# Modulated transformer block: state-space, convolution, Fourier and window-attention mixers, then squared-ReLU feed-forward

A Trainium2 kernel in Tile, and a series of changes to it. Each change is traced through the code, then its result is given.

The kernel normalises and modulates the input, projects it, and feeds several mixers: a bidirectional state-space scan, a gated convolution, a Fourier mix and windowed attention, followed by a squared-ReLU feed-forward part. The state-space part runs eight blocks of `GB = 2` groups. `ssm_setup` and `ssm_tables` of block `b + 1` are issued before `ssm_main` of block `b`, so coefficients, Toeplitz tiles and weights rotate through tagged slots. In `ssm_main`, PE forms chunk inputs in PSUM, the vector and GPSIMD engines rotate them by sine and cosine tables, `V.tensor_tensor_scan` runs the recurrence with forward states on partitions 0 to 63 and backward states on 64 to 127, and PE accumulates the output in `py`. Tracked accesses to each tile, in code order, supply the semaphore waits between the engines.

## The inputs

The reference program's inputs, by name, type and shape:

~~~text
x: float32 [1, 1024, 1024]
c: float32 [1, 1024]
ctx: float32 [1, 256, 1024]
c_ctx: float32 [1024]
w_mod: float32 [1, 1024, 6144]
b_mod: float32 [1, 6144]
g_norm_mix: float32 [1, 1024]
w_in: float32 [1, 1024, 1792]
conv_w_dw: float32 [1, 31, 256]
conv_b_dw: float32 [1, 256]
conv_ln_g: float32 [1, 256]
conv_ln_b: float32 [1, 256]
conv_w_pw: float32 [1, 256, 256]
conv_b_pw: float32 [1, 256]
fnet_w: float32 [1, 256, 256]
fnet_b: float32 [1, 256]
na_rpb: float32 [1, 4, 15, 31]
ssm_a_re: float32 [1, 2, 16, 64]
ssm_a_im: float32 [1, 2, 16, 64]
ssm_log_dt: float32 [1, 2, 16]
ssm_b_re: float32 [1, 2, 16, 64, 16]
ssm_b_im: float32 [1, 2, 16, 64, 16]
ssm_c_re: float32 [1, 2, 16, 16, 64]
ssm_c_im: float32 [1, 2, 16, 16, 64]
ssm_d: float32 [1, 256]
ssm_w_glu: float32 [1, 256, 512]
ssm_b_glu: float32 [1, 512]
g_group: float32 [1, 1024]
w_out: float32 [1, 1024, 1024]
b_out: float32 [1, 1024]
g_norm_mlp: float32 [1, 1024]
w_ff1: float32 [1, 1024, 4096]
b_ff1: float32 [1, 4096]
w_ff2: float32 [1, 4096, 1024]
b_ff2: float32 [1, 1024]
g_final: float32 [1024]
~~~

## The kernel

This version passes the check below. Parts that the changes do not touch are left out, as marked.

~~~python
from contextlib import ExitStack
import numpy as np
import concourse.bass as bass
import concourse.tile as tile
from concourse import mybir
F32 = mybir.dt.float32
F32R = mybir.dt.float32r
I32 = mybir.dt.int32
AF = mybir.ActivationFunctionType
ALU = mybir.AluOpType
AX = mybir.AxisListType
PSUM = bass.MemoryType.PSUM
DRAM = bass.MemoryType.DRAM
P = 128
T = 1024
H = 512
TC = 256
EPS = 1e-6
MAGIC = 12582912.0
TWO_PI = 6.2831845
PI_ = 3.14159225
NQ = 190
COLS = {}
_n = 0
for _name, _w in (("b_mod", 48), ("g_mix", 8), ("g_mlp", 8), ("b_out", 8),
# ... lines 26 to 30 left out
NCOLS = _n
CST = {}
_n = 0
for _name, _w in (("ident", 128), ("bdc", 128), ("bds", 128), ("nidx", NQ), ("sel", 2), ("idk", 16),
                  ("rowm", 24), ("colm", 96)):
    CST[_name] = (_n, _w)
    _n += _w
NCST = _n
def ap(t, off, pat):
    return bass.AP(tensor=t.tensor, offset=t.offset + off, ap=[list(p) for p in pat])
def body(tc, A, out, dbg=None):
    nc = tc.nc
    V, S, G, PE, SP = nc.vector, nc.scalar, nc.gpsimd, nc.tensor, nc.sync
    dbg = dbg or {}
    X1 = 0
    SQ1 = V
    NG, NS, NM, NF, NA = False, False, True, False, True
    es = ExitStack()
    def open_pool(name, side=None, space=None, stack=None):
        kw = dict(name=name, bufs=1)
        if space is not None:
            kw["space"] = space
        if side is not None:
            kw["side"] = side
        if space is not DRAM:
            kw["reuse_waits"] = "tile"
        return (stack or es).enter_context(tc.tile_pool(**kw))
    def tap(name, src):
        if name in dbg:
            SP.dma_start(dbg[name], src)
    const = open_pool("const", "left")
    low = ExitStack()
# ... lines 63 to 69 left out
    def psum_phase(**tags):
        if cur:
            cur["stack"].close()
        cur["stack"] = ExitStack()
        cur["pool"] = open_pool("psum", space=PSUM, stack=cur["stack"])
        cur["tags"] = tags
    def ps_tile(tag, name, n=512):
        return cur["pool"].tile([P, n], F32, name=name, tag=tag, bufs=cur["tags"][tag])
    def mm_tile(name="mm"):
        return ps_tile("mm", name)
    def at_tile(name="at"):
        return ps_tile("at", name)
    def st_tile(name="st"):
        return ps_tile("st", name)
    psum_phase(mm=2, at=2, st=2, gv=1, gn=1)
    cols = clow.tile([P, NCOLS - 40], F32, name="cols")
    SP.dma_start(cols, A["cols"][:, 0:NCOLS - 40])
    colf = const.tile([P, 40], F32, name="colf")
    ident = const.tile([P, P], F32, name="ident")
    cst = clow.tile([P, NCST - P], F32, name="cst")
    def C(name, i=0, n=1):
        o, w = COLS[name]
        return cols[:, o + i:o + i + n]
    def CF(name, i=0, n=1):
        o, w = COLS[name]
        return colf[:, o - NCOLS + 40 + i:o - NCOLS + 40 + i + n]
    def K(name):
        o, w = CST[name]
        return cst[:, o - P:o - P + w]
    inv256 = clow.tile([P, P], F32, name="inv256")
    V.memset(inv256, 1.0 / 256)
    invc = const.tile([P, 2], F32, name="invc")
    V.memset(invc[:, 0:1], 1.0 / 1024)
    V.memset(invc[:, 1:2], 1.0 / 256)
    epsc = const.tile([P, 1], F32, name="epsc")
    V.memset(epsc, EPS)
    mod = clow.tile([P, 6, 8, 2], F32, name="mod")
    gsc = clow.tile([P, 8, 2], F32, name="gsc")
    gsc2 = clow.tile([P, 8], F32, name="gsc2")
    gb2 = clow.tile([P, 8], F32, name="gb2")
    sT = clow.tile([P, 8, 32], F32, name="sT")
    V.memset(sT, 0.0)
    cc = C("cc", 0, 16)
    cth = clow.tile([P, 16], F32, name="cth")
# ... lines 114 to 116 left out
    def gemv(pool, wm, n, place, pt=None):
        pg = (pt or st_tile)("pg")
        for k in range(8):
            q = k % 4
            PE.matmul(pg[32 * q:32 * q + 32, :n], sT[:, k, :], wm(k), start=k < 4, stop=k >= 4,
                      skip_group_check=True)
        rows = pool.tile([P, n], F32, name="gv_rows", tag="gv_rows", bufs=2)
        S.copy(rows, pg[:, :n])
        pc = (pt or st_tile)("pc")
        for b in range(n // P):
            PE.matmul(pc[:, 2 * b:2 * b + 2], rows[:, b * P:(b + 1) * P], K("sel"), start=True, stop=True)
        for b in range(n // P):
            place(b, pc[:, 2 * b:2 * b + 2])
    def set_mod(t, k, src):
        V.tensor_scalar(mod[:, t, k, :src.shape[-1]], src, 0.5, C("b_mod", t * 8 + k), ALU.mult, ALU.add)
    def rsqrt(pool, src, n, scale=1.0):
        rt = lambda name, dt=F32: pool.tile([P, 4], dt, name=name, tag=name, bufs=2)[:, :n]
        x, f, t, g = rt("rx"), rt("rf"), rt("rt"), rt("rg", I32)
        V.tensor_scalar(x, src, scale, EPS, ALU.mult, ALU.add)
        V.tensor_copy(f, x.bitcast(I32))
        V.tensor_scalar(f, f, -0.5, 1597463007.0, ALU.mult, ALU.add)
# ... lines 138 to 144 left out
        return f
    def rstd_col(pool, pt, acc, n, wi, newton=True):
        nb = n // P
        pa = pt("pa")
        for b in range(nb):
            PE.matmul(pa[:, b:b + 1], acc[:, b * P:(b + 1) * P], invc[:, wi:wi + 1], start=True, stop=True)
        if not newton:
            sd = pool.tile([P, 4], F32, name="sd", tag="sd", bufs=2)
            S.activation(sd[:, :nb], pa[:, :nb], AF.Sqrt, bias=epsc)
            rc = pool.tile([P, 4], F32, name="rc", tag="rc", bufs=2)
            V.reciprocal(rc[:, :nb], sd[:, :nb])
            return rc
        return rsqrt(pool, pa[:, :nb], nb)
    def rstd_row(pt, rc, n):
        pb = pt("pb")
        for b in range(n // P):
            PE.matmul(pb[:, b * P:(b + 1) * P], rc[:, b:b + 1].to_broadcast([P, P]), ident, start=True, stop=True)
        return pb
    def rstd_bc(pool, acc, n, wi, pt, newton=True):
        return rstd_row(pt, rstd_col(pool, pt, acc, n, wi, newton), n)
    def sumsq(pool, xs, n, eng=V):
        acc = pool.tile([P, n], F32, name="acc", tag="sqa", bufs=2)
        for k in range(8):
            if k == 0:
                S.activation(acc, xs[k], AF.Square)
            else:
                sq = pool.tile([P, n], F32, name="sq", tag="nt", bufs=3)
                S.activation(sq, xs[k], AF.Square)
                eng.tensor_tensor(acc, acc, sq, ALU.add)
        return acc
    def normchunk(pool, x, n, g, sh, pb, name, tag, hpool):
        t = pool.tile([P, n], F32, name="nt", tag="nt", bufs=3)
        V.scalar_tensor_tensor(t, x, g, pb[:, :n], ALU.mult, ALU.mult)
        nb = 32 if tag == "h" else 16
        hi = hpool.tile([P, n], F32R, name=name + "h", tag=tag, bufs=nb)
        S.activation(hi, t, AF.Identity, bias=sh)
        lo = hpool.tile([P, n], F32R, name=name + "l", tag=tag, bufs=nb)
        cur["norm"] = V.scalar_tensor_tensor(lo, t, sh, hi.bitcast(F32), ALU.add, ALU.subtract).ins
        return hi, lo
    def modnorm(pool, acc, xs, n, gcol, scol, name, tag, hpool, order=range(8), pt=None):
        pb = rstd_bc(pool, acc, n, 0, pt or at_tile, NM)
        hl_ = {k: normchunk(pool, xs[k], n, gcol(k), scol(k), pb, name, tag, hpool) for k in order}
        return [hl_[k][0] for k in range(8)], [hl_[k][1] for k in range(8)]
    def load_w(src, lo_eng=None, name="w"):
        raw = wts.tile([P, 8, P], F32, name="wraw", tag="wraw", bufs=3)
        SP.dma_start(raw, src)
        hi = wts.tile([P, 8, P], F32R, name="whi", tag="whi", bufs=3)
        S.activation(hi, raw, AF.Copy)
        lo = wts.tile([P, 8, P], F32R, name="wlo", tag="wlo", bufs=3)
        (lo_eng or G).tensor_tensor(lo, raw, hi.bitcast(F32), ALU.subtract)
        return hi, lo
    def mm3(o, pairs):
        n = len(pairs)
        for i, (sh, sl, mh, ml) in enumerate(pairs):
            PE.matmul(o, sh, mh, start=i == 0, stop=False)
            PE.matmul(o, sh, ml, start=False, stop=False)
            PE.matmul(o, sl, mh, start=False, stop=i == n - 1)
    def split(dst_hi, dst_lo, src, lo_eng=None):
        S.activation(dst_hi, src, AF.Copy)
        (lo_eng or G).tensor_tensor(dst_lo, src, dst_hi.bitcast(F32), ALU.subtract)
    def group_norm_d(pool, g, src, dst):
        sq = [pool.tile([P, H], F32, name="gsq", tag="gsq", bufs=2) for _ in range(2)]
        for m in range(2):
            S.activation(sq[m], src[m], AF.Square)
        V.tensor_tensor(sq[0], sq[0], sq[1], ALU.add)
        rs = rstd_bc(pool, sq[0], H, 1, lambda name: ps_tile("gn", name), NG)
        for m in range(2):
            V.scalar_tensor_tensor(src[m], src[m], C("g_group", 2 * g + m), rs, ALU.mult, ALU.mult)
            SP.dma_start(dst[m], src[m])
    q_d = dram.tile([256, T], F32, name="q_d")
    KW = T + 2 * TC
    k_d = dram.tile([256, KW], F32, name="k_d")
    v_d = dram.tile([T, 256], F32, name="v_d")
    vc_d = dram.tile([TC, 256], F32, name="vc_d")
    u_d = dram.tile([2, P, T], F32, name="u_d")
    us_d = dram.tile([256, 8, 160], F32, name="us_d")
    kb = dram.tile([16, 16, 15, 16], F32, name="kb")
    ys_d = dram.tile([256, 8, P], F32, name="ys_d")
    yg_d = dram.tile([2, 2, P, T], F32, name="yg_d")
# ... lines 224 to 226 left out
    def load_x(hf):
        x = [p1.tile([P, 2, H], F32, name="x", tag="x", bufs=8) for _ in range(4)]
        for q in range(4):
            SP.dma_start(x[q], A["xT"][:, 2 * q:2 * q + 2, hf * H:(hf + 1) * H])
        xt.append([x[k // 2][:, k % 2, :] for k in range(8)])
    hh, hl = [[], []], [[], []]
    def norm_x(hf, pb, k):
        a_, b_ = normchunk(p1, xt[hf][k], H, gsc[:, k, 0:1], mod[:, 0, k, 0:1], pb, "x", "h", hp)
        hh[hf].append(a_)
        hl[hf].append(b_)
    FIRST = (12, 13, 8)
    cw = {}
    def load_wm(k):
        r = [p1.tile([P, 4, 256], F32, name="wm", tag="wm", bufs=3),
             wts.tile([P, 4, 256], F32, name="wm", tag="wraw", bufs=3)]
        for q in range(2):
            SP.dma_start(r[q], A["wmodA"][k][:, 4 * q:4 * q + 4, :])
        return lambda k_: r[k_ // 4][:, k_ % 4, :]
    pbs = []
    def add_rstd(hf):
        pbs.append(sumsq(p1, xt[hf], H, (V, SQ1)[hf]))
        S.copy(pbs[hf], rstd_bc(p1, pbs[hf], H, 0, (mm_tile, at_tile)[hf], NS))
    load_x(0)
    SP.dma_start(ident, A["cst"][:, 0:P])
    for k in range(8):
        wm = load_wm(k)
        if k == 0:
            SP.dma_start(cst, A["cst"][:, P:])
            add_rstd(0)
        gemv(p1, wm, 256, lambda b, src, k=k: set_mod(b, k, src))
        V.tensor_scalar(gsc[:, k, :], mod[:, 1, k, :], 1.0, C("g_mix", k), ALU.add, ALU.mult)
        if k < 3:
# ... lines 259 to 271 left out
    MODS = 16
    def mods(n):
        for _ in range(n):
            i, rows = mod_state
            if i < MODS:
                wm = wts.tile([P, 8, P], F32, name="wmB", tag="wraw", bufs=3)
# ... lines 278 to 292 left out
            if i < MODS:
                mod_state[0], mod_state[1] = i + 1, gv.tile([P, P], F32, name="gv_rows", tag="gv_rows", bufs=2)
                S.copy(mod_state[1], pg)
    def x_steps(w, hf, done, tag="mm"):
        o = ps_tile(tag, "mm")
        for k in range(8):
            for i, (a_, b_) in enumerate(((w[0], hh), (w[0], hl), (w[1], hh))):
                PE.matmul(o, a_[:, k, :], b_[hf][k], start=k == 0 and i == 0, stop=k == 7 and i == 2)
                yield
        done(o)
    def x_tile(w, hf, tag="mm"):
        r = []
        for _ in x_steps(w, hf, r.append, tag):
            pass
        return r[0]
    def e2_tile(name):
        return xp.tile([P, H], F32, name=name, tag="e2", bufs=4)
    def ev_ssm(m, hf, o):
        t = e2_tile("pS").rearrange("p (j c) -> p j c", j=8)
        S.copy(t[:, ::-1, :], o.rearrange("p (c j) -> p j c", j=8))
        S.dma_start(us_d[m * P:(m + 1) * P, :, 32 + hf * 64:96 + hf * 64], t)
    def ev_k(ti, hf, o):
        t = e2_tile("kt")
        S.copy(t, o)
        S.dma_start(k_d[(ti - 8) * P:(ti - 7) * P, TC + hf * H:TC + (hf + 1) * H], t)
    def ev_q(ti, hf, o):
        t = qt_[ti][:, hf * H:(hf + 1) * H]
        S.copy(t.rearrange("p (j r c) -> p j r c", j=4, c=16), o.rearrange("p (r j c) -> p j r c", j=4, c=16))
        S.dma_start(q_d[(ti - 6) * P:(ti - 5) * P, hf * H:(hf + 1) * H], t)
    def ev_u(ti, hf, o):
        t = e2_tile("ut")
        S.copy(t, o)
        S.dma_start(u_d[ti - 4, :, hf * H:(hf + 1) * H], t)
    SP.dma_start(colf, A["cols"][:, NCOLS - 40:])
    ctt = []
    for k in range(8):
        ctt.append(xp.tile([P, TC], F32, name="ctt", tag="hc", bufs=16))
# ... lines 330 to 341 left out
    def c_tile(w):
        o = mm_tile()
        mm3(o[:, :TC], [(w[0][:, k, :], w[1][:, k, :], ch[k], cl[k]) for k in range(8)])
        return o
    for m in range(2):
        o = c_tile(cw[12 + m])
        pC = xp.tile([P, 8, 32], F32, name="pC", tag="pC", bufs=1)
        S.copy(pC[:, ::-1, :], o[:, :TC].rearrange("p (c j) -> p j c", j=8))
        S.dma_start(us_d[m * P:(m + 1) * P, :, 0:32], pC)
    def k_ctx(ti):
        o = c_tile(cw[ti])
        kc = xp.tile([P, TC], F32, name="kc", tag="pC", bufs=1)
        S.copy(kc, o[:, :TC])
        for c0 in (0, TC + T):
            S.dma_start(k_d[(ti - 8) * P:(ti - 7) * P, c0:c0 + TC], kc)
# ... lines 357 to 362 left out
    def tn(name, pool=None):
        return (pool or tp).tile([P, 16], F32, name="t_" + name)
    E_ = G
# ... lines 366 to 368 left out
    def expparts(x, pre):
# ... lines 370 to 379 left out
        ni = tp.tile([P, 16], I32, name="t_" + pre + "i")
# ... lines 381 to 383 left out
    def tt(o, a, b, op, eng=None):
        (eng or E_).tensor_tensor(o, a, b, op)
        return o
# ... lines 387 to 396 left out
    def frac(x):
        E_.tensor_scalar(kk, x, MAGIC, MAGIC, ALU.add, ALU.subtract)
        tt(x, x, kk, ALU.subtract)
# ... lines 400 to 410 left out
    pw_r = tp.tile([P, 10, 16], F32, name="pw_r")
    pw_i = tp.tile([P, 10, 16], F32, name="pw_i")
# ... lines 413 to 423 left out
    tt(iv, iv, t0, ALU.add)
    V.reciprocal(iv, iv)
    tt(zr, mr, are, ALU.mult)
    tt(t0, mi, aim, ALU.mult)
# ... lines 428 to 433 left out
    def cmul(orr, oi, ar_, ai_, br_, bi_, shape, tg, eng, neg_i=False):
        def tmp_():
            if shape is None:
                return sp.tile([P, 2, 160], F32, name="cm", tag="ss", bufs=4).rearrange(
                    "p a b -> p (a b)")[:, :256].rearrange("p (a b) -> p a b", a=16)
            return tp.tile(shape, F32, name="cm", tag=tg, bufs=2)
# ... lines 440 to 445 left out
        if neg_i:
            V.scalar_tensor_tensor(oi, oi, -1.0, t2, ALU.mult, ALU.subtract)
        else:
            eng.tensor_tensor(oi, oi, t2, ALU.add)
    def powstep(lo, n, base):
        bc = lambda t: t[:, base, None, :].to_broadcast([P, n, 16])
        cmul(pw_r[:, lo:lo + n, :], pw_i[:, lo:lo + n, :], bc(pw_r), bc(pw_i),
             pw_r[:, lo - base:lo - base + n, :], pw_i[:, lo - base:lo - base + n, :], [P, n, 16], f"pt{n}", E_)
    powstep(2, 1, 1)
    powstep(3, 2, 2)
    powstep(5, 4, 4)
    powstep(9, 1, 8)
    pa_r = sp.tile([P, 10, 16], F32, name="pa_r")
    pa_i = sp.tile([P, 10, 16], F32, name="pa_i")
    pb_r = sp.tile([P, 8, 16], F32, name="pb_r")
    pb_i = sp.tile([P, 8, 16], F32, name="pb_i")
    for dst, src in ((pa_r, pw_r), (pa_i, pw_i)):
        V.tensor_copy(dst[0:64], src[0:64])
        V.tensor_copy(dst[64:128], src[64:128, ::-1, :])
    for dst, src in ((pb_r, pw_r), (pb_i, pw_i)):
        V.tensor_copy(dst[0:64], src[0:64, 0:8, :])
        V.tensor_copy(dst[64:128], src[64:128, 7::-1, :])
    rho, th_h, th_l = [tn(n, sp) for n in ("rho", "thh", "thl")]
    th8 = tn("th8")
    tt(rho, Ee, Ee, ALU.mult)
# ... lines 471 to 476 left out
    bn = [sp.tile([P, 2, 160], F32, name="bn", tag="ss", bufs=4).rearrange("p a b -> p (a b)")[:, :256]
          for _ in range(2)]
    cn = sp.tile([P, 2, 256], F32, name="cn")
# ... lines 480 to 484 left out
    bb_r = sp.tile([P, 16, 16], F32, name="bb_r")
    bb_i = sp.tile([P, 16, 16], F32, name="bb_i")
    cmul(bb_r, bb_i, bc16(zr), bc16(zi), b3(bn[0]), b3(bn[1]), None, "ss", G)
    tst.close()
    bm = sp.tile([P, 2, 16, 32], F32, name="bm")
    G.memset(bm[:, :, :, 16:32], 0.0)
    G.tensor_copy(bm[:, 0, :, 0:16], bb_r)
    G.tensor_copy(bm[:, 1, :, 0:16], bb_i)
    GB = 2
    NB_ = 16 // GB
# ... lines 495 to 497 left out
    def tmp(name, w, tag):
        return sp2.tile([P, GB, w], F32, name=name, tag=tag, bufs=2)
    def tms(name, w):
        return sp.tile([P, GB, w], F32, name=name, tag="ss", bufs=4)
    cx_ = sp.tile([P, 2, GB, 240], F32, name="cx_")
    G.memset(cx_, 0.0)
    def ssm_setup(b):
        g0 = GB * b
        gs = slice(g0, g0 + GB)
        pbx = lambda t: t[:, :, gs].rearrange("p j g -> p g j")[:, :, :, None].to_broadcast([P, GB, 8, 16])
        bbx = lambda t: t[:, gs, None, :].to_broadcast([P, GB, 8, 16])
        wn = [tms(f"wn{i}", P) for i in range(2)]
        t1, t2 = tms("ws1", P), tms("ws2", P)
        G.tensor_tensor(v4(wn[0]), pbx(pb_r), bbx(bb_r), ALU.mult)
        G.tensor_tensor(v4(t1), pbx(pb_i), bbx(bb_i), ALU.mult)
        V.tensor_tensor(wn[0], wn[0], t1, ALU.subtract)
        G.tensor_tensor(v4(wn[1]), pbx(pb_r), bbx(bb_i), ALU.mult)
        G.tensor_tensor(v4(t2), pbx(pb_i), bbx(bb_r), ALU.mult)
        V.tensor_tensor(wn[1], wn[1], t2, ALU.add)
        ca = sp.tile([P, 2, GB, 160], F32, name="ca", tag="ca", bufs=3)
        pax = lambda t: t[:, :, gs].rearrange("p s g -> p g s")[:, :, :, None].to_broadcast([P, GB, 10, 16])
        cx = lambda i: b3(cn[:, i, :])[:, gs, None, :].to_broadcast([P, GB, 10, 16])
        t1, t2 = tms("cs1", 160), tms("cs2", 160)
        G.tensor_tensor(v4(ca[:, 0]), pax(pa_r), cx(0), ALU.mult)
        G.tensor_tensor(v4(t1), pax(pa_i), cx(1), ALU.mult)
        G.tensor_tensor(ca[:, 0], ca[:, 0], t1, ALU.subtract)
        G.tensor_tensor(v4(ca[:, 1]), pax(pa_r), cx(1), ALU.mult)
        G.tensor_tensor(v4(t2), pax(pa_i), cx(0), ALU.mult)
        V.scalar_tensor_tensor(ca[:, 1], ca[:, 1], -1.0, t2, ALU.mult, ALU.subtract)
        pk = st_tile("pk")
        fw, bw = slice(0, 64), slice(64, 128)
        S.copy(cx_[fw, :, :, 112:240], ca[fw, :, :, 0:128])
        S.copy(cx_[bw, :, :, 0:128], ca[bw, :, :, 32:160])
        for g in range(GB):
            for i in range(2):
                PE.matmul(pk[32 * g:32 * g + 32, 0:240], bm[:, i, g0 + g, :], cx_[:, i, g, :],
                          start=i == 0, stop=i == 1, skip_group_check=True)
        kt_ = sp.tile([32 * GB, 240], F32, name="kt_", tag="kt_", bufs=2)
        S.copy(kt_, pk[:32 * GB, :240])
        V.scalar_tensor_tensor(kt_[:, 112:128], K("idk")[:32 * GB], C("ssm_d", b)[:32 * GB],
                               kt_[:, 112:128], ALU.mult, ALU.add)
        tz = sp.tile([P, GB, P], F32, name="tz", tag="tz", bufs=3)
        for g in range(GB):
            o_ = (g0 + g) * 240
            SP.dma_start(ap(kb, o_, [[3840, 16], [1, 240]]), kt_[32 * g:32 * g + 16, :])
            SP.dma_start(tz[:, g, :], ap(kb, o_, [[16, 8], [3840, 16], [1, 128]]))
        wt = sp.tile([P, GB, 2, P], F32, name="wt", tag="wt", bufs=3)
        pt = st_tile("pt")
        for g in range(GB):
            for i in range(2):
                PE.transpose(pt[:, (2 * g + i) * P:(2 * g + i + 1) * P], wn[i][:, g, :], ident)
        S.copy(wt.rearrange("p a b c -> p (a b c)"), pt[:, :2 * GB * P])
        return ca, tz, wt
    def ssm_tables(b):
        g0 = GB * b
        ph, p2 = [sp2.tile([P, GB, NQ], F32, name=n, tag=n, bufs=1) for n in ("ph", "p2")]
        for g in range(GB):
            S.activation(ph[:, g, :], K("nidx"), AF.Copy, scale=th_h[:, g0 + g:g0 + g + 1])
        V.tensor_scalar(fl(p2), fl(ph), MAGIC, MAGIC, ALU.add, ALU.subtract)
        V.tensor_tensor(fl(ph), fl(p2), fl(ph), ALU.subtract)
        for g in range(GB):
            V.scalar_tensor_tensor(ph[:, g, :], K("nidx"), th_l[:, g0 + g:g0 + g + 1], ph[:, g, :],
                                   ALU.mult, ALU.subtract)
        V.tensor_scalar(fl(p2), fl(ph), MAGIC, MAGIC, ALU.add, ALU.subtract)
        V.tensor_tensor(fl(ph), fl(p2), fl(ph), ALU.subtract)
        snt = sp2.tile([P, GB, NQ], F32, name="snt", tag="sn", bufs=2)
        cst_ = sp2.tile([P, GB, NQ], F32, name="cst_", tag="cs_", bufs=2)
        S.activation(fl(snt), fl(ph), AF.Sin, scale=-TWO_PI)
        S.activation(fl(p2), fl(ph), AF.Sin, scale=PI_)
        S.activation(fl(cst_), fl(p2), AF.Square)
        V.tensor_scalar(fl(cst_), fl(cst_), -2.0, 1.0, ALU.mult, ALU.add)
        return snt, cst_
    def ssm_main(b, ca, tz, wt, snt, cst_):
        g0 = GB * b
        U = sp2.tile([P, GB, 192], F32, name="U", tag="U", bufs=2)
        for g in range(GB):
            SP.dma_start(U[:, g, 0:160], ap(us_d, (GB * b + g) * 16 * 1280, [[160, 8], [1280, 16], [1, 160]]))
        G.tensor_copy(U[:, :, 160:192], U[:, :, 0:32])
        Ss = sp2.tile([P, 2, GB, NQ], F32, name="Ss", tag="Ss", bufs=2)
        for g in range(GB):
            ps = at_tile("ps")
            for i in range(2):
                for d in range(2):
                    PE.matmul(ps[64 * d:64 * d + 64, i * NQ:(i + 1) * NQ], wt[:, g, i, 64 * d:64 * d + 64],
                              U[:, g, 2 * d:2 * d + NQ], start=True, stop=True, skip_group_check=True)
            S.copy(Ss[:, :, g, :], ps[:, :2 * NQ].rearrange("p (i q) -> p i q", i=2))
        s_r, s_i = fl(Ss[:, 0]), fl(Ss[:, 1])
        r1, r2, r3, r4 = [tmp(f"ro{i}", NQ, t) for i, t in enumerate(("ra", "rc", "rb", "rc"))]
        V.tensor_tensor(fl(r1), s_r, fl(cst_), ALU.mult)
        G.tensor_tensor(fl(r2), s_i, fl(snt), ALU.mult)
        V.tensor_tensor(fl(r3), s_i, fl(cst_), ALU.mult)
        G.tensor_tensor(fl(r4), s_r, fl(snt), ALU.mult)
        V.tensor_tensor(fl(r1), fl(r1), fl(r2), ALU.add)
        V.tensor_tensor(fl(r3), fl(r3), fl(r4), ALU.subtract)
        for i, src in ((0, r1), (1, r3)):
            for g in range(GB):
                f_, b_ = slice(0, 64), slice(64, 128)
                r_ = rho[:, g0 + g:g0 + g + 1].to_broadcast([P, NQ])
                V.tensor_tensor_scan(Ss[f_, i, g, :], r_[f_], src[f_, g, :], 0.0, ALU.mult, ALU.add)
                V.tensor_tensor_scan(Ss[b_, i, g, ::-1], r_[b_], src[b_, g, ::-1], 0.0, ALU.mult, ALU.add)
        xs = slice(31, 159)
        h1, h2_, h3, h4 = [tmp(f"hr{i}", P, t) for i, t in enumerate(("ra", "rc", "rb", "rc"))]
        V.tensor_tensor(h1, Ss[:, 0, :, xs], cst_[:, :, xs], ALU.mult)
        G.tensor_tensor(h2_, Ss[:, 1, :, xs], snt[:, :, xs], ALU.mult)
        V.tensor_tensor(h3, Ss[:, 1, :, xs], cst_[:, :, xs], ALU.mult)
        G.tensor_tensor(h4, Ss[:, 0, :, xs], snt[:, :, xs], ALU.mult)
        V.tensor_tensor(h1, h1, h2_, ALU.subtract)
        V.tensor_tensor(h3, h3, h4, ALU.add)
        py = at_tile("py")
        for g in range(GB):
            o = py[:, g * P:(g + 1) * P]
            PE.matmul(o, tz[:, g, :], U[:, g, 32:160], start=True, stop=False)
            PE.matmul(o, ca[:, 0, g, 16:144], h1[:, g, :], start=False, stop=False)
            PE.matmul(o, ca[:, 1, g, 16:144], h3[:, g, :], start=False, stop=True)
        yt = tmp("yt", P, "yt")
        S.copy(fl(yt), py[:, :GB * P])
        for g in range(GB):
            S.dma_start(ap(ys_d, (GB * b + g) * 16 * 1024, [[128, 8], [1024, 16], [1, 128]]), yt[:, g, :])
    ready = [ssm_setup(0) + ssm_tables(0)]
    for b in range(NB_):
        if b + 1 < NB_:
            ready.append(ssm_setup(b + 1) + ssm_tables(b + 1))
        ssm_main(b, *ready[b])
    tap("ys", ys_d)
    sset.close()
# ... lines 623 to 637 left out
    for tb in range(10):
        o = mm_tile()
        pairs = []
        for k in range(8):
            if tb < 8:
                hf, b = divmod(tb, 4)
                a_, b_ = hh[hf][k][:, b * P:(b + 1) * P], hl[hf][k][:, b * P:(b + 1) * P]
            else:
                b = tb - 8
                a_, b_ = ch[k][:, b * P:(b + 1) * P], cl[k][:, b * P:(b + 1) * P]
            pairs.append((a_, b_, wv[k // 4][0][:, k % 4, :], wv[k // 4][1][:, k % 4, :]))
        mm3(o[:, :256], pairs)
        vt = xp.tile([P, 256], F32, name="vt", tag="vt", bufs=1)
        S.copy(vt, o[:, :256])
        if tb < 8:
            S.dma_start(v_d[tb * P:(tb + 1) * P, :], vt)
        else:
            S.dma_start(vc_d[(tb - 8) * P:(tb - 7) * P, :], vt)
    tap("v", v_d)
# ... lines 657 to 660 left out
    for m in range(2):
        v = cp.tile([P, T + 30], F32, name=f"cv{m}")
# ... lines 663 to 665 left out
    wdw = cp.tile([P, 62], F32, name="wdw")
    V.tensor_scalar(wdw, C("w_dw", 0, 62), 0.5, None, ALU.mult)
    def conv_in(m):
        w = load_w(A["w_in"][2 + m])
        gth = [cp.tile([P, H], F32, name="cth", tag="csq", bufs=2) for _ in range(2)]
# ... lines 671 to 680 left out
    q4 = lambda name, dt=F32: sh.tile([P, T], dt, name=name, tag="q4", bufs=9)
# ... lines 682 to 688 left out
    bg = gp.tile([P, 4], F32, name="bg")
    V.tensor_scalar(bg, C("b_glu", 0, 4), 0.5, None, ALU.mult)
    yv = ap(ys_d, 0, [[T, P], [P * T, 2], [1, T]])
    for hf in range(2):
        sl = slice(hf * H, (hf + 1) * H)
        ysb = h2(q4("ysb"))
        SP.dma_start(ysb, yv[:, :, sl])
# ... lines 696 to 698 left out
        for m in range(2):
# ... lines 700 to 703 left out
            th = gp.tile([P, H], F32, name="gth", tag="gth", bufs=4)
            S.activation(th, og, AF.Tanh, scale=0.5, bias=bg[:, 2 + m:3 + m])
            a1 = gp.tile([P, H], F32, name="ga", tag="gsq", bufs=2)
# ... lines 707 to 715 left out
    fwr = gp.tile([P, 2, 256], F32, name="fwr", tag="gsq", bufs=2)
    SP.dma_start(fwr, A["w_fnet"])
    fwh = gp.tile([P, 2, 256], F32R, name="fwh")
    fwl = gp.tile([P, 2, 256], F32R, name="fwl")
# ... lines 720 to 743 left out
    Z = []
# ... lines 745 to 780 left out
    for m in range(2):
        w = ws[m]
        a_, b_ = gp.tile([P, H], F32, name="fa", tag="gsq", bufs=2), gp.tile([P, H], F32, name="fb", tag="gsq", bufs=2)
# ... lines 784 to 822 left out
    vcx = ka.tile([P, 2, 256], F32, name="vcx")
    SP.dma_start(vcx, ap(vc_d, 0, [[256, P], [P * 256, 2], [1, 256]]))
    bts = []
    for jc in range(3):
        bts.append(ka.tile([P, 1024], F32, name=f"bt{jc}"))
        G.memset(bts[jc][:, 384:640], 0.0)
    JC, C0 = (0, 1, 1, 2), (0, 8, 24, 32)
    NU = 32
    heads, windows, state = {}, {}, {}
    unit = lambda n: (n // 16, n // 4 % 4, n % 4)
    def prep_bias(q):
        if q < 8:
            rh, hd = q // 4, q % 4
            windows[q] = ka.tile([P, 12, 48], F32, name="wt_", tag="wt_", bufs=2)
            SP.dma_start(windows[q], A["rpb"][hd, :, 4 - 4 * rh:16 - 4 * rh, :])
# ... lines 838 to 849 left out
    def prep_values(p, j):
        rh, pr = divmod(p, 2)
        vw = ka.tile([P, 3, P], F32, name="vw", tag="vw", bufs=4)
        for i in range(3):
            SP.dma_start(vw[:, i, :], ap(v_d, ((rh + i) * 256 + C0[j]) * 256 + pr * P, [[64 * 256, 4], [256, 32], [1, P]]))
        state["vw", p, j] = vw
    def bias(n):
        rh, hd, j = unit(n)
        jc, side = JC[j], hd % 2
# ... lines 859 to 873 left out
    NP_TAPS = 7
    accs = [None, None]
    def tap_steps(m, hf):
        if hf == 0:
            accs[m] = cp.tile([P, T], F32, name="cacc", tag="c4", bufs=2)
# ... lines 879 to 882 left out
        pacc = cp.tile([P, H], F32, name="pacc", tag="csq", bufs=2)
# ... lines 884 to 886 left out
        for n, k in enumerate(range(NP_TAPS + 1, 31)):
            if done < NP_TAPS and done * (30 - NP_TAPS) <= n * NP_TAPS:
                t = cp.tile([P, H], F32, name="ptmp", tag="csq", bufs=2)
# ... lines 890 to 911 left out
    csq = lambda name, dt=F32: mp.tile([P, H], dt, name=name, tag="lsq", bufs=5)
    X = [[None] * 8, [None] * 8]
    pairs_ = [[], []]
    gt1 = lambda k: mod[:, 2, k, 0:1]
    gb1 = clow.tile([P, 8], F32, name="gb1")
    V.tensor_tensor(gb1, mod[:, 2, :, 0], C("b_out", 0, 8), ALU.mult)
    def bias_res(hf, ks):
        for k in ks:
            V.tensor_scalar(X[hf][k], X[hf][k], gb1[:, k:k + 1], None, ALU.add)
    def load_res(hf):
        for q in range(4):
            x = resp[hf].tile([P, 2, H], F32, name="X", tag="X", bufs=4)
# ... lines 924 to 931 left out
    def g_tiles(g, hf, m):
        gt_[g, hf, m] = [gt_p.tile([P, H], F32R, name=n_, tag="g", bufs=16) for n_ in ("gh", "gl")]
        return gt_[g, hf, m]
# ... lines 935 to 964 left out
    ORDER = (6, 7, 2, 3, 0, 1, 4, 5)
    outk, held = {}, {}
    def w_part(o, w, cs_, first, last):
        for c in cs_:
            hi, lo = gt_[c // 2, 1, c % 2]
            PE.matmul(o, w[0][:, c, :], hi, start=first and c == cs_[0], stop=False)
            PE.matmul(o, w[0][:, c, :], lo, start=False, stop=False)
            PE.matmul(o, w[1][:, c, :], hi, start=False, stop=last and c == cs_[-1])
    def w_close(k, o):
        V.scalar_tensor_tensor(X[1][k], o, gt1(k), X[1][k], ALU.mult, ALU.add)
    def hold(k, cs_, o=None):
        if o is not None:
            held[k] = o
        w_part(held[k], outk[k], cs_, cs_[0] == ORDER[0], cs_[-1] == ORDER[-1])
    def ch_tile(name):
        return ps_tile("ch", name)
    def rstd_steps(pool, sqs, out):
        rc = rstd_col(pool, ch_tile, sqs[0], H, 1, NA)
        yield
        out.append(rstd_row(ch_tile, rc, H))
    lnc = mp.tile([P, 4], F32, name="lnc")
    pwh = mp.tile([P, 2, 256], F32R, name="pwh")
    pwl = mp.tile([P, 2, 256], F32R, name="pwl")
    def ln_setup():
        V.tensor_scalar(lnc[:, 0:2], C("ln_g", 0, 2), 0.5, None, ALU.mult)
        V.tensor_scalar(lnc[:, 2:4], C("ln_b", 0, 2), 0.5, None, ALU.mult)
        pwr = csq("pwr").rearrange("p (k c) -> p k c", k=2)
        SP.dma_start(pwr, A["w_pw"])
        V.tensor_scalar(pwr, pwr, 0.5, None, ALU.mult)
        split(pwh, pwl, pwr)
# ... lines 995 to 1046 left out
    yna = [apool.tile([P, 4, 256], F32, name=f"yna{rh}") for rh in range(2)]
    ssq = apool.tile([P, 2, 4], F32, name="ssq")
    pT = ps_tile("T", "p_t", 1024)
    def na_steps(rh):
        y = yna[rh]
        for j in range(4):
            t = apool.tile([P, 640], F32, name="nsq", tag="ptt", bufs=2)
# ... lines 1054 to 1059 left out
        for m in range(2):
# ... lines 1061 to 1066 left out
            t = apool.tile([P, 640], F32, name="ntk", tag="ptt", bufs=2)[:, :H]
# ... lines 1068 to 1070 left out
    def scores(n):
# ... lines 1072 to 1074 left out
        if j == 0:
            state["st", n // 4] = apool.tile([P, 12], F32, name="st_", tag="st_", bufs=3)
# ... lines 1077 to 1089 left out
        pr_ = apool.tile([P, 640], F32, name="pr_", tag="pr_", bufs=2)
# ... lines 1091 to 1100 left out
    def transposes(n):
        pr_ = state["p", n]
        for i in range(5):
            PE.transpose(pT[:, i * P:(i + 1) * P], pr_[:, i * P:(i + 1) * P], ident)
        ptt = apool.tile([P, 640], F32, name="ptt", tag="ptt", bufs=2)
        S.copy(ptt, pT[:, :640])
        state["t", n] = ptt
# ... lines 1108 to 1123 left out
    def bulk_steps():
        yield from w_steps(3, 0)
        yield from w_steps(1, 0)
        yield from w_steps(0, 0)
        yield from w_steps(2, 0)
    def taps():
        for hf in range(2):
            yield from tap_steps(1, hf)
    def mod_steps():
        for i in range(mod_state[0], 32, 2):
            wm = []
            for q in range(2):
                wm.append(wts.tile([P, 8, P], F32, name="wmB", tag="wraw", bufs=3))
# ... lines 1137 to 1145 left out
            for q in range(2):
                rows.append(gv.tile([P, P], F32, name="gv_rows", tag="gv_rows", bufs=2))
# ... lines 1148 to 1156 left out
    GL = {19: (3, 1, (0,)), 21: (3, 1, (1,)), 23: (1, 1, (0,)), 25: (1, 1, (1,))}
# ... lines 1158 to 1161 left out
    TAPS = 9
# ... lines 1163 to 1166 left out
    FILL, START = 6, 4
    def fill(n, it=bulk):
        for _ in range(n):
            next(it, None)
    LG = (-1, 2, 1, 2, 6, 2, 3, 4)
# ... lines 1172 to 1231 left out
    gt2c = const.tile([P, 8], F32, name="gt2c")
# ... lines 1233 to 1247 left out
    def mid_norm(hf, pool, tag):
        nh[hf], nl[hf] = mods_of(hf, pool, tag)
        for k in range(8):
            S.activation(X[hf][k], X[hf][k], AF.Identity, bias=gb2[:, k:k + 1])
    MN = 3
# ... lines 1253 to 1270 left out
    AHEAD = 5
    ES, EP = V, G
    MAN = {mybir.EngineType.PE, mybir.EngineType.Activation, mybir.EngineType.Pool, mybir.EngineType.DVE}
    ON_V = ((0, 1, 3, 4, 6, 7), (2, 5))
    SEGS = ((1, 0, 512), (0, 0, 256), (0, 256, 256))
    def w_split(a):
        n = a.shape[1]
        hi, lo = [wf.tile([P, 2, P], F32R, name=s, tag=s, bufs=6)[:, :n] for s in ("w2h", "w2l")]
        S.activation(hi, a, AF.Copy)
        G.tensor_tensor(lo, a, hi.bitcast(F32), ALU.subtract)
        return hi, lo
    def w1_load(f, i):
        r = wf.tile([P, 4, P], F32, name="w1r", tag="w1r", bufs=4)
        SP.dma_start(r, A["w_ff1"][f, :, 4 * i:4 * i + 4])
        return r
    def w2_load(u, p):
        t = wf.tile([P, 5, P], F32, name="w2r", tag="w2r", bufs=2)
        SP.dma_start(t[:, 0:4], A["w_ff2"][u, p])
        return t
    def mm3w(o, w, i, m, start, stop):
        for j, (a_, m_) in enumerate(((w[0], m[0]), (w[0], m[1]), (w[1], m[0]))):
            PE.matmul(o, a_[:, i, :], m_, start=start and j == 0, stop=stop and j == 2, skip_group_check=True)
    def f_tile():
        return fin.tile([P, H], F32, name="ft", tag="ft", bufs=4)
    def act(t, f, src=None):
        S.activation(t, t if src is None else src, AF.Relu, bias=CF("b_ff1", f))
        S.activation(t, t, AF.Square)
    def h_split(t, extra=False):
        if extra:
            hi, lo = [th_p.tile([P, H], F32R, name=s, tag=s, bufs=3) for s in ("th", "tl")]
        else:
            hi, lo = [fin.tile([P, H], F32R, name=s, tag=s, bufs=4) for s in ("fh", "fl")]
# ... lines 1303 to 1305 left out
    def add_x(hf, k, o, c0=0, n=H):
        x = X[hf][k][:, c0:c0 + n]
        return V.scalar_tensor_tensor(x, o, gt2(k), x, ALU.mult, ALU.add).ins
    B = lambda hf, k0: [(nh[hf][k], nl[hf][k]) for k in range(k0, k0 + 4)]
# ... lines 1310 to 1340 left out
    def ff2(o, k, hf, w, hid, c0=0, n=H):
        for f in range(2):
            mm3w(o[:, :n], w, 2 * (k % 2) + f if w[0].shape[1] == 4 else f, [t[:, c0:c0 + n] for t in hid[f, hf]], f == 0, f == 1)
        return add_x(hf, k, o[:, :n], c0, n)
# ... lines 1345 to 1352 left out
        def __init__(self):
            self.seq, self.prep, self.w, self.due = [], {}, {}, {}
        def entry(self, key, fn):
            self.prep[key] = fn
        def add(self, key, mm, post=None):
            self.seq.append((key, mm, post))
# ... lines 1359 to 1377 left out
    def raw2_load(g):
        raw2[g] = w2_load(g // 4, g % 4)
    def q_pieces(u):
# ... lines 1381 to 1383 left out
        def load(i):
            if u + 1 < NU2:
                raws.setdefault(u + 1, []).append(w1_load(2 * u + 2 + i // 2, i % 2))
        def bank(tag):
            if tag not in st:
                st[tag] = ps_tile(tag, tag)
            return st[tag]
        def prep(name, h):
            def fn():
                a11, a12, a21, a22 = raws[u]
                if h == 0 and name == "s1":
                    st["ws"] = wf.tile([P, 4, P], F32, name="ws", tag="ws", bufs=1)
# ... lines 1396 to 1414 left out
        def new(i, bank_):
            ts[i] = f_tile()
            S.copy(ts[i], bank_)
        def more(i, bank_, also=None):
            V.tensor_tensor(ts[i], ts[i], bank_, ALU.add)
            if also:
                also()
            act(ts[i], 2 * u + i // 20)
        def part(key, i, extra=False):
            d[key] = h_split(ts[i], extra)
        def sums():
            V.tensor_tensor(ts[11], ts[12], ts[11], ALU.subtract)
            V.tensor_tensor(ts[12], ts[22], ts[12], ALU.subtract)
            V.tensor_tensor(ts[22], ts[22], ts[11], ALU.subtract)
        def begin_21():
            ts[21] = f_tile()
            act(ts[21], 2 * u + 1, st["qa"])
        def sum_21():
            V.tensor_tensor(ts[21], ts[21], ts[22], ALU.subtract)
# ... lines 1434 to 1447 left out
            def mm(w):
                o = bank(tag)
                for k in range(2):
                    mm3w(o, w, k, b[2 * h + k], start and h == 0 and k == 0, h == 1 and k == 1)
# ... lines 1452 to 1460 left out
                def prep(p=p, i=i):
                    w = w_split(raw2[4 * u + p][:, 2 * i:2 * i + 2])
                    if i:
                        raw2_load(4 * u + p + 2)
                    return w
# ... lines 1466 to 1493 left out
            def prod(name, i, tag, key, hf, k, start, bk=bk, p=p):
                def mm(w):
                    if start:
                        bk[tag] = ps_tile(tag, tag)
                    mm3w(bk[tag], w, i, units[u][key], start, True)
                return lambda: pc.add((u, p, name), mm, (lambda: add_x(hf, k, bk[tag]),))
# ... lines 1500 to 1513 left out
    with tc.manual_schedule(engines={mybir.EngineType.PE}):
# ... lines 1515 to 1528 left out
        t1_t = lambda: th_p.tile([P, H], F32R, name="c1", tag="c1", bufs=8)
        cb_t = lambda: comb.tile([P, H], F32R, name="cb", tag="cb", bufs=16)
        g_t = lambda: gt_p.tile([P, H], F32R, name="c4", tag="g", bufs=16)
# ... lines 1532 to 1535 left out
        c3 = combine(G, lambda k: wf.tile([P, 4, P], F32, name="ws", tag="ws", bufs=1).rearrange("p a b -> p (a b)"), ((b22, ALU.subtract, b12),), cb_t)
# ... lines 1537 to 1554 left out
    def final(hf, c0, n, acc):
        pb = rstd_bc(last, acc, n, 0, at_tile, NF)
        rb = last.tile([P, H], F32, name="rb", tag="rb", bufs=2)[:, :n]
# ... lines 1558 to 1575 left out
    for hf, c0, n in SEGS:
        acc = last.tile([P, H], F32, name="acc", tag="sqa", bufs=2)[:, :n]
        for k in range(8):
            ff2(mm_tile("f2"), k, hf, ws[k // 2], units[NU2 - 1], c0, n)
            x = X[hf][k][:, c0:c0 + n]
            if k == 0:
                S.activation(acc, x, AF.Square)
            else:
                sq = last.tile([P, H], F32, name="sq", tag="nt", bufs=3)[:, :n]
                S.activation(sq, x, AF.Square)
                V.tensor_tensor(acc, acc, sq, ALU.add)
        if todo:
            final(*todo.pop())
        todo.append((hf, c0, n, acc))
    final(*todo.pop())
    cur["stack"].close()
    es.close()
def _colv(v):
    return np.ascontiguousarray(v.reshape(-1, P).T)
def ssm_d(d):
    o = np.zeros((2, 2, 32, 8), np.float32)
    o[:, :, :16] = d.reshape(8, 2, 16).transpose(1, 2, 0)
    return o.reshape(P, 8)
def prep(inp):
    a = {k: np.asarray(v) for k, v in inp.items()}
    A = {}
# ... lines 1602 to 1638 left out
    A = {k: np.ascontiguousarray(v, dtype=np.float32) for k, v in A.items()}
    A.update(shape_constants())
    return A
def shape_constants():
    c = {}
    k = np.arange(64)
    ang = 2 * np.pi * ((k[:, None] * k[None, :]) % 64) / 64
    bd = np.zeros((2, P, P))
    for i in range(2):
        s = slice(64 * i, 64 * i + 64)
        bd[0, s, s] = np.cos(ang) / 256
        bd[1, s, s] = np.sin(ang) / 256
    nidx = np.zeros((P, NQ))
    nidx[:64] = np.arange(NQ)
    nidx[64:] = NQ - 1 - np.arange(NQ)
    sel = np.zeros((P, 2))
    for q in range(4):
        for v in range(2):
# ... lines 1657 to 1662 left out
    for rh in range(2):
        for r in range(8):
            r0 = min(max(8 * rh + r - 4, 0), 8) - 4 * rh
            rowm[r, :, rh, r0:r0 + 8] = 0
    for jc, (q0, kc0) in enumerate(((0, 0), (16, 8), (48, 32))):
        for cq in range(16):
            c0 = min(max(q0 + cq - 8, 0), 48) - kc0
            colm[:, cq, jc, c0:c0 + 16] = 0
    c["cst"] = np.concatenate([np.eye(P), bd[0], bd[1], nidx, sel, idk, rowm.reshape(P, 24), colm.reshape(P, 96)], axis=1)
    d = np.zeros((4, 2, P, 256))
    tk = np.arange(256).reshape(2, P, 1)
    for i in range(2):
        n = 2 * tk + i
        d[i] = np.cos(2 * np.pi * (n * np.arange(256) % 1024) / 1024)
        d[2 + i] = np.sin(2 * np.pi * (n * np.arange(1, 257) % 1024) / 1024)
    d[2, :, :, 255] = np.cos(np.pi * (tk[:, :, 0] % 2))
    c["dft"] = d.transpose(2, 0, 1, 3).reshape(P, 8, 256)
    c["alt"] = (1 - 2 * (np.arange(257) % 2))[None, :]
    return {k: np.ascontiguousarray(v, dtype=np.float32) for k, v in c.items()}
def kernel(**inputs):
    import concourse.bacc as bacc
    from concourse.bass_utils import run_bass_kernel_spmd
    A = prep(inputs)
    nc = bacc.Bacc("TRN2", target_bir_lowering=False, num_devices=1)
    aps = {k: nc.dram_tensor("in_" + k, v.shape, F32, kind="ExternalInput").ap() for k, v in A.items()}
    out = nc.dram_tensor("out_0", (P, 8, T), F32, kind="ExternalOutput").ap()
# ... lines 1689 to 1694 left out
~~~

## The check

Each version is built for the chip and then run in the instruction-level simulator with its race detector on. The run must end, and the outputs must be finite and agree with the reference within bounds. A version can fail by a data race (a PSUM bank conflict among them), a semaphore race, a deadlock, NaN or inf, wrong values, a read of memory that it has not written, or a refusal by the build. The simulator fills memory that was never written with NaN and refuses most reads of bytes that still belong to an earlier tile. Tile gives a tile its slot at its first write; tiles of one tag take their slots in the order in which the code first writes them, while other ready work may be reordered; a deadlock over slots is found when the kernel is built.

## Change 1, to the kernel above

~~~diff
--- before.py
+++ after.py
@@ -547,7 +547,7 @@
             for i in range(2):
                 PE.transpose(pt[:, (2 * g + i) * P:(2 * g + i + 1) * P], wn[i][:, g, :], ident)
         S.copy(wt.rearrange("p a b c -> p (a b c)"), pt[:, :2 * GB * P])
-        return ca, tz, wt
+        return cx_, tz, wt
     def ssm_tables(b):
         g0 = GB * b
         ph, p2 = [sp2.tile([P, GB, NQ], F32, name=n, tag=n, bufs=1) for n in ("ph", "p2")]
~~~

`ssm_setup` returns `cx_` in place of `ca`, so `ssm_main`, whose parameter is still named `ca`, takes columns 16:144 of `cx_` as the stationary operand of its two `py` matmuls against `h1` and `h3`. Two things are to be checked: whether columns 16:144 of `cx_` hold on both partition halves the coefficients that `ca` holds there, and whether `cx_` still holds block `b` when `ssm_main(b)` reads it.

`ca[:, 0, g, 16:144]` held 128 coefficient columns on all 128 partitions, one for each output partition of `py`. `ssm_setup` fills the other tile with `S.copy(cx_[fw, :, :, 112:240], ca[fw, :, :, 0:128])` and `S.copy(cx_[bw, :, :, 0:128], ca[bw, :, :, 32:160])`; what these leave stays zero from `G.memset(cx_, 0.0)`. On partitions 0 to 63, columns 16 to 111 of `cx_` are therefore zero, and 112 to 143 hold `ca` columns 0 to 31. On partitions 64 to 127, columns 16 to 127 hold `ca` columns 48 to 159, and 128 to 143 are zero. Neither half matches `ca` columns 16 to 143.

`cx_` is one tile made outside `ssm_setup`, and the loop calls `ssm_setup(b + 1)` before `ssm_main(b, *ready[b])`. Accesses to a tile are ordered as written, so blocks 0 to 6 multiply by the next block's coefficients, without a race. Block 7 reads its own data, and there the column fault still stands. Every block adds finite but wrong terms to `py`, and `yt` carries them into `ys_d`.

Verdict: it gives wrong values.

Result: the version gave wrong values.

~~~text
output 0 (1, 1024, 1024): relative error 6.243e-02 (under 2e-2 is asked for); farthest at (0, 212, 256): 18.598186492919922 for 21.237478256225586
~~~

## Change 2, to the kernel above

~~~diff
--- before.py
+++ after.py
@@ -19,7 +19,7 @@
 MAGIC = 12582912.0
 TWO_PI = 6.2831845
 PI_ = 3.14159225
-NQ = 190
+NQ = 159
 COLS = {}
 _n = 0
 for _name, _w in (("b_mod", 48), ("g_mix", 8), ("g_mlp", 8), ("b_out", 8),
@@ -499,8 +499,9 @@
         return sp2.tile([P, GB, w], F32, name=name, tag=tag, bufs=2)
     def tms(name, w):
         return sp.tile([P, GB, w], F32, name=name, tag="ss", bufs=4)
-    cx_ = sp.tile([P, 2, GB, 240], F32, name="cx_")
-    G.memset(cx_, 0.0)
+    cxs = [sp.tile([P, 2, GB, 272], F32, name=f"cx{i}") for i in range(3)]
+    for t in cxs:
+        G.memset(t, 0.0)
     def ssm_setup(b):
         g0 = GB * b
         gs = slice(g0, g0 + GB)
@@ -514,7 +515,8 @@
         G.tensor_tensor(v4(wn[1]), pbx(pb_r), bbx(bb_i), ALU.mult)
         G.tensor_tensor(v4(t2), pbx(pb_i), bbx(bb_r), ALU.mult)
         V.tensor_tensor(wn[1], wn[1], t2, ALU.add)
-        ca = sp.tile([P, 2, GB, 160], F32, name="ca", tag="ca", bufs=3)
+        ca = sp.tile([P, 2, GB, 160], F32, name="ca", tag="ca", bufs=1)
+        cx_ = cxs[b % 3]
         pax = lambda t: t[:, :, gs].rearrange("p s g -> p g s")[:, :, :, None].to_broadcast([P, GB, 10, 16])
         cx = lambda i: b3(cn[:, i, :])[:, gs, None, :].to_broadcast([P, GB, 10, 16])
         t1, t2 = tms("cs1", 160), tms("cs2", 160)
@@ -526,11 +528,11 @@
         V.scalar_tensor_tensor(ca[:, 1], ca[:, 1], -1.0, t2, ALU.mult, ALU.subtract)
         pk = st_tile("pk")
         fw, bw = slice(0, 64), slice(64, 128)
-        S.copy(cx_[fw, :, :, 112:240], ca[fw, :, :, 0:128])
-        S.copy(cx_[bw, :, :, 0:128], ca[bw, :, :, 32:160])
+        S.copy(cx_[fw, :, :, 128:272], ca[fw, :, :, 0:144])
+        S.copy(cx_[bw, :, :, 0:144], ca[bw, :, :, 16:160])
         for g in range(GB):
             for i in range(2):
-                PE.matmul(pk[32 * g:32 * g + 32, 0:240], bm[:, i, g0 + g, :], cx_[:, i, g, :],
+                PE.matmul(pk[32 * g:32 * g + 32, 0:240], bm[:, i, g0 + g, :], cx_[:, i, g, 16:256],
                           start=i == 0, stop=i == 1, skip_group_check=True)
         kt_ = sp.tile([32 * GB, 240], F32, name="kt_", tag="kt_", bufs=2)
         S.copy(kt_, pk[:32 * GB, :240])
@@ -547,7 +549,7 @@
             for i in range(2):
                 PE.transpose(pt[:, (2 * g + i) * P:(2 * g + i + 1) * P], wn[i][:, g, :], ident)
         S.copy(wt.rearrange("p a b c -> p (a b c)"), pt[:, :2 * GB * P])
-        return ca, tz, wt
+        return cx_, tz, wt
     def ssm_tables(b):
         g0 = GB * b
         ph, p2 = [sp2.tile([P, GB, NQ], F32, name=n, tag=n, bufs=1) for n in ("ph", "p2")]
@@ -567,7 +569,7 @@
         S.activation(fl(cst_), fl(p2), AF.Square)
         V.tensor_scalar(fl(cst_), fl(cst_), -2.0, 1.0, ALU.mult, ALU.add)
         return snt, cst_
-    def ssm_main(b, ca, tz, wt, snt, cst_):
+    def ssm_main(b, cx_, tz, wt, snt, cst_):
         g0 = GB * b
         U = sp2.tile([P, GB, 192], F32, name="U", tag="U", bufs=2)
         for g in range(GB):
@@ -579,7 +581,8 @@
             for i in range(2):
                 for d in range(2):
                     PE.matmul(ps[64 * d:64 * d + 64, i * NQ:(i + 1) * NQ], wt[:, g, i, 64 * d:64 * d + 64],
-                              U[:, g, 2 * d:2 * d + NQ], start=True, stop=True, skip_group_check=True)
+                              U[:, g, 191:191 - NQ:-1] if d else U[:, g, 0:NQ], start=True, stop=True,
+                              skip_group_check=True)
             S.copy(Ss[:, :, g, :], ps[:, :2 * NQ].rearrange("p (i q) -> p i q", i=2))
         s_r, s_i = fl(Ss[:, 0]), fl(Ss[:, 1])
         r1, r2, r3, r4 = [tmp(f"ro{i}", NQ, t) for i, t in enumerate(("ra", "rc", "rb", "rc"))]
@@ -591,10 +594,8 @@
         V.tensor_tensor(fl(r3), fl(r3), fl(r4), ALU.subtract)
         for i, src in ((0, r1), (1, r3)):
             for g in range(GB):
-                f_, b_ = slice(0, 64), slice(64, 128)
                 r_ = rho[:, g0 + g:g0 + g + 1].to_broadcast([P, NQ])
-                V.tensor_tensor_scan(Ss[f_, i, g, :], r_[f_], src[f_, g, :], 0.0, ALU.mult, ALU.add)
-                V.tensor_tensor_scan(Ss[b_, i, g, ::-1], r_[b_], src[b_, g, ::-1], 0.0, ALU.mult, ALU.add)
+                V.tensor_tensor_scan(Ss[:, i, g, :], r_, src[:, g, :], 0.0, ALU.mult, ALU.add)
         xs = slice(31, 159)
         h1, h2_, h3, h4 = [tmp(f"hr{i}", P, t) for i, t in enumerate(("ra", "rc", "rb", "rc"))]
         V.tensor_tensor(h1, Ss[:, 0, :, xs], cst_[:, :, xs], ALU.mult)
@@ -607,8 +608,9 @@
         for g in range(GB):
             o = py[:, g * P:(g + 1) * P]
             PE.matmul(o, tz[:, g, :], U[:, g, 32:160], start=True, stop=False)
-            PE.matmul(o, ca[:, 0, g, 16:144], h1[:, g, :], start=False, stop=False)
-            PE.matmul(o, ca[:, 1, g, 16:144], h3[:, g, :], start=False, stop=True)
+            for i, h in enumerate((h1, h3)):
+                PE.matmul(o, cx_[:, i, g, 144:272], h[:, g, :], start=False, stop=False)
+                PE.matmul(o, cx_[:, i, g, 0:128], h[:, g, ::-1], start=False, stop=i == 1)
         yt = tmp("yt", P, "yt")
         S.copy(fl(yt), py[:, :GB * P])
         for g in range(GB):
@@ -1649,8 +1651,7 @@
         bd[0, s, s] = np.cos(ang) / 256
         bd[1, s, s] = np.sin(ang) / 256
     nidx = np.zeros((P, NQ))
-    nidx[:64] = np.arange(NQ)
-    nidx[64:] = NQ - 1 - np.arange(NQ)
+    nidx[:] = np.arange(NQ)
     sel = np.zeros((P, 2))
     for q in range(4):
         for v in range(2):
~~~

The backward half of the state scan now runs in reversed column order with `NQ` at 159, and `ssm_main` reads its coefficients from three rotating zero-padded `cxs` buffers. Two things are to be checked: whether reversed `U`, `nidx`, the single scan and `h[:, g, ::-1]` agree on each backward column's position, and whether each `cxs` buffer holds zeros wherever a 128-partition matmul must ignore one direction.

With `NQ = 159`, `U[:, g, 191:191 - NQ:-1]` runs from column 191 down to 33, which is 159 columns. All are written: 0 to 159 by the DMA, 160 to 191 by `G.tensor_copy`. Backward column n thus holds the product for `U` column 191 - n, `nidx` is n, and the single scan walks n upwards, so phase and recurrence advance together from the far end. Output c reads `U[:, g, 32:160]` at 32 + c and needs the backward state that ends at `U` column 33 + c, so n = 158 - c. In `xs = slice(31, 159)` that is column 127 - c, which `h[:, g, ::-1]` delivers at c.

Each `cxs` buffer is zeroed once. Every setup rewrites only columns 128 to 271 on partitions 0 to 63 and 0 to 143 on 64 to 127. Slice `144:272` is `ca` 16 to 143 forward and zero backward; `0:128` is zero forward and `ca` 16 to 143 backward. Slice `16:256` gives `pk` its 240 columns. `b % 3` keeps block b + 1 off block b's buffer. `ca`, now with `bufs=1`, is last read by the two copies of its own setup, so the next block's `ca` waits for nothing later.

Verdict: it passes the check.

Result: the version passed the check.

## Change 3, to the kernel above

~~~diff
--- before.py
+++ after.py
@@ -579,7 +579,8 @@
             for i in range(2):
                 for d in range(2):
                     PE.matmul(ps[64 * d:64 * d + 64, i * NQ:(i + 1) * NQ], wt[:, g, i, 64 * d:64 * d + 64],
-                              U[:, g, 2 * d:2 * d + NQ], start=True, stop=True, skip_group_check=True)
+                              U[:, g, 191:191 - NQ:-1] if d else U[:, g, 0:NQ], start=True, stop=True,
+                              skip_group_check=True)
             S.copy(Ss[:, :, g, :], ps[:, :2 * NQ].rearrange("p (i q) -> p i q", i=2))
         s_r, s_i = fl(Ss[:, 0]), fl(Ss[:, 1])
         r1, r2, r3, r4 = [tmp(f"ro{i}", NQ, t) for i, t in enumerate(("ra", "rc", "rb", "rc"))]
~~~

The matmuls into partitions 64:128 of `ps` now read `U` from column 191 downwards instead of columns 2 to 191 upwards; the scans, `nidx` and the `py` matmuls stay as they were. Two things are to be checked: whether the slice `191:191 - NQ:-1` names exactly `NQ` written columns of `U`, and whether the backward half's column order agrees with `nidx`, the `::-1` scan and the `xs` slice.

`NQ` is 190, so `191:191 - NQ:-1` is `191:1:-1`: columns 191 down to 2, which are 190 columns. `U` has 192, with 0 to 159 from the DMA and 160 to 191 from `G.tensor_copy(U[:, :, 160:192], U[:, :, 0:32])`. The slice is complete and written.

Backward column q of `ps` now comes from `U` column 191 - q. `nidx[64:]` is `NQ - 1 - np.arange(NQ)`, so it is 0 at q = 189, and the backward scan walks `Ss[b_, i, g, ::-1]` from q = 189 down to 0. Its first input is thus `U` column 2 and its last is column 191. Phase and scan still agree with each other, but they run over the sequence in ascending order.

`xs = slice(31, 159)` takes q = 31 + c for output c, whose own input is `U[:, g, 32:160]` at column 32 + c. The backward state must cover `U` columns 191 down to 33 + c; it now covers 2 up to 160 - c. At c = 0 that is 2 to 160 in place of 33 to 191, so `py` receives finite but wrong backward terms.

Verdict: it gives wrong values.

Result: the version gave wrong values.

~~~text
output 0 (1, 1024, 1024): relative error 4.596e-02 (under 2e-2 is asked for); farthest at (0, 943, 524): 11.54160213470459 for 9.65311336517334
~~~

## Change 4, on top of change 2

~~~diff
--- before.py
+++ after.py
@@ -581,8 +581,7 @@
             for i in range(2):
                 for d in range(2):
                     PE.matmul(ps[64 * d:64 * d + 64, i * NQ:(i + 1) * NQ], wt[:, g, i, 64 * d:64 * d + 64],
-                              U[:, g, 191:191 - NQ:-1] if d else U[:, g, 0:NQ], start=True, stop=True,
-                              skip_group_check=True)
+                              U[:, g, 2 * d:2 * d + NQ], start=True, stop=True, skip_group_check=True)
             S.copy(Ss[:, :, g, :], ps[:, :2 * NQ].rearrange("p (i q) -> p i q", i=2))
         s_r, s_i = fl(Ss[:, 0]), fl(Ss[:, 1])
         r1, r2, r3, r4 = [tmp(f"ro{i}", NQ, t) for i, t in enumerate(("ra", "rc", "rb", "rc"))]
@@ -594,8 +593,10 @@
         V.tensor_tensor(fl(r3), fl(r3), fl(r4), ALU.subtract)
         for i, src in ((0, r1), (1, r3)):
             for g in range(GB):
+                f_, b_ = slice(0, 64), slice(64, 128)
                 r_ = rho[:, g0 + g:g0 + g + 1].to_broadcast([P, NQ])
-                V.tensor_tensor_scan(Ss[:, i, g, :], r_, src[:, g, :], 0.0, ALU.mult, ALU.add)
+                V.tensor_tensor_scan(Ss[f_, i, g, :], r_[f_], src[f_, g, :], 0.0, ALU.mult, ALU.add)
+                V.tensor_tensor_scan(Ss[b_, i, g, ::-1], r_[b_], src[b_, g, ::-1], 0.0, ALU.mult, ALU.add)
         xs = slice(31, 159)
         h1, h2_, h3, h4 = [tmp(f"hr{i}", P, t) for i, t in enumerate(("ra", "rc", "rb", "rc"))]
         V.tensor_tensor(h1, Ss[:, 0, :, xs], cst_[:, :, xs], ALU.mult)
~~~

The backward matmuls return to reading `U` upwards from column 2, and the scan is split again into a forward half and a `::-1` half, while `NQ`, `nidx` and the `py` matmuls keep their new form. Two things are to be checked: whether `2 * d:2 * d + NQ` covers every `U` column the backward scan needs, and whether backward columns of `Ss` are ordered as `nidx` and `h[:, g, ::-1]` require.

`2 * d:2 * d + NQ` with `NQ = 159` and d = 1 is `2:161`, so backward column q of `ps` holds `U` column q + 2, from 2 to 160. The backward state for output c must start at `U` column 191 and run down to 33 + c. Columns 161 to 191, 31 of them, never enter the product, so the scan starts 31 columns too late for every output.

The split scan walks `Ss[b_, i, g, ::-1]` from q = 158 down to 0, so the state at q covers `U` columns q + 2 to 160. `py` pairs the backward coefficients with `h[:, g, ::-1]`: output c takes column 127 - c of `xs`, which is q = 158 - c. At c = 0 it gets the state of `U` column 160 alone, where columns 33 to 191 are due.

The tables are also turned the wrong way: `nidx[:] = np.arange(NQ)` falls by one at each step of the descending scan, although the rotation needs it to rise. Every operand is written and finite, and the backward contribution to `py` is wrong.

Verdict: it gives wrong values.

Result: the version gave wrong values.

~~~text
output 0 (1, 1024, 1024): relative error 4.592e-02 (under 2e-2 is asked for); farthest at (0, 308, 468): -3.7501602172851562 for -2.052691698074341
~~~

## Change 5, to the kernel above

~~~diff
--- before.py
+++ after.py
@@ -19,7 +19,7 @@
 MAGIC = 12582912.0
 TWO_PI = 6.2831845
 PI_ = 3.14159225
-NQ = 190
+NQ = 159
 COLS = {}
 _n = 0
 for _name, _w in (("b_mod", 48), ("g_mix", 8), ("g_mlp", 8), ("b_out", 8),
@@ -579,7 +579,8 @@
             for i in range(2):
                 for d in range(2):
                     PE.matmul(ps[64 * d:64 * d + 64, i * NQ:(i + 1) * NQ], wt[:, g, i, 64 * d:64 * d + 64],
-                              U[:, g, 2 * d:2 * d + NQ], start=True, stop=True, skip_group_check=True)
+                              U[:, g, 191:191 - NQ:-1] if d else U[:, g, 0:NQ], start=True, stop=True,
+                              skip_group_check=True)
             S.copy(Ss[:, :, g, :], ps[:, :2 * NQ].rearrange("p (i q) -> p i q", i=2))
         s_r, s_i = fl(Ss[:, 0]), fl(Ss[:, 1])
         r1, r2, r3, r4 = [tmp(f"ro{i}", NQ, t) for i, t in enumerate(("ra", "rc", "rb", "rc"))]
@@ -591,10 +592,8 @@
         V.tensor_tensor(fl(r3), fl(r3), fl(r4), ALU.subtract)
         for i, src in ((0, r1), (1, r3)):
             for g in range(GB):
-                f_, b_ = slice(0, 64), slice(64, 128)
                 r_ = rho[:, g0 + g:g0 + g + 1].to_broadcast([P, NQ])
-                V.tensor_tensor_scan(Ss[f_, i, g, :], r_[f_], src[f_, g, :], 0.0, ALU.mult, ALU.add)
-                V.tensor_tensor_scan(Ss[b_, i, g, ::-1], r_[b_], src[b_, g, ::-1], 0.0, ALU.mult, ALU.add)
+                V.tensor_tensor_scan(Ss[:, i, g, :], r_, src[:, g, :], 0.0, ALU.mult, ALU.add)
         xs = slice(31, 159)
         h1, h2_, h3, h4 = [tmp(f"hr{i}", P, t) for i, t in enumerate(("ra", "rc", "rb", "rc"))]
         V.tensor_tensor(h1, Ss[:, 0, :, xs], cst_[:, :, xs], ALU.mult)
@@ -607,8 +606,9 @@
         for g in range(GB):
             o = py[:, g * P:(g + 1) * P]
             PE.matmul(o, tz[:, g, :], U[:, g, 32:160], start=True, stop=False)
-            PE.matmul(o, ca[:, 0, g, 16:144], h1[:, g, :], start=False, stop=False)
-            PE.matmul(o, ca[:, 1, g, 16:144], h3[:, g, :], start=False, stop=True)
+            for d, (p_, c_) in enumerate(((slice(0, 64), slice(None)), (slice(64, 128), slice(None, None, -1)))):
+                for i, h in enumerate((h1, h3)):
+                    PE.matmul(o, ca[p_, i, g, 16:144], h[p_, g, c_], start=False, stop=d == 1 and i == 1)
         yt = tmp("yt", P, "yt")
         S.copy(fl(yt), py[:, :GB * P])
         for g in range(GB):
@@ -1649,8 +1649,7 @@
         bd[0, s, s] = np.cos(ang) / 256
         bd[1, s, s] = np.sin(ang) / 256
     nidx = np.zeros((P, NQ))
-    nidx[:64] = np.arange(NQ)
-    nidx[64:] = NQ - 1 - np.arange(NQ)
+    nidx[:] = np.arange(NQ)
     sel = np.zeros((P, 2))
     for q in range(4):
         for v in range(2):
~~~

The backward scan runs in reversed column order with `NQ` at 159, and each `py` product with `ca` becomes separate matmuls over partitions 0:64 and 64:128, the latter reading `h1` and `h3` reversed. Two things are to be checked: whether 64-partition matmuls from both row halves may accumulate into the same `py` region, and whether reversed `U`, `nidx` and `c_` place each backward column at its output position.

`ca[p_, i, g, 16:144]` and `h[p_, g, c_]` lie on partitions 0 to 63 for d = 0 and 64 to 127 for d = 1, so the two sets use different row tiles of the PE array. All write `o = py[:, g * P:(g + 1) * P]`: 128 partitions, hence all four quadrants, and 128 fp32 columns of one bank. After `tz`, the order is `h1` and `h3` with d = 0, then `h1` reversed with d = 1. Between the `h3` matmul of d = 0 and the first of d = 1 stands no instruction of another engine, and no semaphore makes the second wait for the first to complete.

The Trainium skill's page "PSUM — Partial Sum Buffer" states that different row tiles cannot access one bank at the same time, that software must synchronise them, and that four or more columns raise a collision error.

Positions are consistent: backward column n is `U` column 191 - n with `nidx` equal to n, and `c_` puts n = 158 - c at output c. The unordered pair of writes to `py` is a race, on the chip as well.

Verdict: it fails with a data race.

Result: the version failed with a data race.

~~~text
PsumBankConflict: PSUM bank conflict (core 0): PE WRITE(py_1310) and the earlier PE WRITE(py_1310) both use PSUM bank 4, partitions 0-31, and nothing orders them: the earlier instruction is PE instruction #462 and engine PE is only synchronized with PE instructions through #451. PSUM collision: two Tensor Engine matmuls from different row tiles (stationary operands at SBUF partitions 0 and 64, tiling mode 64x128) write the same PSUM bank quadrant (partitions 0-127 and 0-127) without ordering. The PE array runs different row tiles of one tiling mode concurrently; on trn2 this is NRT error 1004 (PSUM_COLLISION) at 4 or more fp32 columns per matmul and silently wrong sums at 1-2 columns. Order the two with a semaphore wait, or put them on different banks. (neuron-cc's scheduler fences such pairs, in a pass concourse does not run; Tile serializes the accesses to each PSUM bank.)
[cut]
~~~
